# A change to a kernel

A Trainium2 kernel in raw Bass. Each change is traced through the code before it is run; then its result is given, and at the end why.

## The inputs

From the reference program:

~~~python
D_MODEL = 1024
BATCH = 1
SEQ = 256
DEPTH = 2
HEAD_DIM = 64
A_HEADS = 4
IDX_HEADS = 8
IDX_DIM = 64
DSA_TOPK_MAX = 256
DSA_IDX_SCALE = (IDX_HEADS ** -0.5) * (IDX_DIM ** -0.5)
B_HEADS = 4
MOBA_BLOCK = 256
MOBA_TOPK = 3
MOBA_Q_CHUNK = 64
C_HEADS = 8
Q_BLOCK = 128
D_FF = 2816
ROPE_THETA = 10000.0
RMS_EPS = 1e-6
A_WIDTH = A_HEADS * HEAD_DIM
B_WIDTH = B_HEADS * HEAD_DIM
C_WIDTH = C_HEADS * HEAD_DIM
MIX_WIDTH = A_WIDTH + B_WIDTH + C_WIDTH
IN_SIZES = (A_WIDTH, HEAD_DIM, HEAD_DIM, IDX_HEADS * IDX_DIM, IDX_DIM, IDX_HEADS,
            B_WIDTH, B_WIDTH, B_WIDTH,
            C_WIDTH, C_WIDTH, C_WIDTH, C_HEADS, C_WIDTH)
IN_WIDTH = sum(IN_SIZES)
CTX_LEN = 256
GRID_W = 64
N_EVEN = (DEPTH + 1) // 2
N_ODD = DEPTH // 2
EPS = 1e-6
ML_HEADS = 4
ML_DQK = 128
ML_DV = 128
ML_CHUNK = 64
ML_QK_W = ML_HEADS * ML_DQK
ML_W = ML_HEADS * ML_DV
ML_GATES = 4 * ML_HEADS
GLA_HEADS = 4
GLA_DK = 64
GLA_DV = 128
GLA_LR = 16
GLA_TAU = 16.0
GLA_CHUNK = 32
RW_HEAD = 64
def setup_inputs(seed=0):
    out = dict(first_inputs(seed))
    for name, value in second_inputs(seed + 1).items():
        if name != "x":
            out[name + "_2"] = value
    return out
def setup_inputs(seed=0):
    import zlib
    import numpy as np
    out = dict(_drawn_inputs(seed))
    spreads = {}
    factors = {'a_q_norm': 5.354,
     'a_k_norm': 4.771,
     'b_q_norm': 5.813,
     'b_k_norm': 6.247,
     'c_q_norm': 5.351,
     'c_k_norm': 4.983,
     'norm_g_2': 3.111,
     'ffn_conv_b_2': 8.0,
     'ev_conv_b_2': 200.0,
     'ev_gla_b_2': 5.902,
     'ev_head_g_2': 113.06,
     'rw_w1_2': 176.774,
     'rw_w2_2': 172.854,
     'rw_a0_2': 5.859,
     'rw_a1_2': 5.848,
     'rw_a2_2': 5.867,
     'rw_w0_2': 3.816}
    for name, (base, spread) in spreads.items():
        noise = np.random.default_rng([zlib.crc32(name.encode()), seed]).standard_normal(out[name].shape)
        drawn = base * np.exp(spread * noise) if base else spread * noise
        out[name] = jnp.asarray(drawn.astype(out[name].dtype))
    for name, factor in factors.items():
        out[name] = (out[name] * factor).astype(out[name].dtype)
    return out
~~~

## The kernel

This version passes the check below. Parts that the changes do not touch are left out, as marked.

~~~python
from contextlib import ExitStack
from collections import namedtuple
import numpy as np
import concourse.bass as bass
from concourse import mybir
F32 = mybir.dt.float32
F32R = mybir.dt.float32r
ALU = mybir.AluOpType
ACT = mybir.ActivationFunctionType
AX = mybir.AxisListType
E05 = float(np.exp(np.float64(-0.5)))
WS = 2048
# ... lines 13 to 15 left out
WHIGH = RING + NSLOT * WS
XHIGH = WHIGH + HIGHS * WS
# ... lines 18 to 23 left out
        for n, key in enumerate(keys):
# ... lines 25 to 42 left out
        self.eng, self.step, self.steps, self.before = eng, step, 0, None
# ... lines 44 to 55 left out
    def tt(self, o, a, b, op, then=None):
        self.turn()
        self.done(self.eng.tensor_tensor(o, a, b, op), then)
    def tsc(self, o, a, s1, s2, op0, op1, then=None):
# ... lines 60 to 64 left out
    def stt(self, o, a, s, b, op0, op1, then=None):
        self.turn()
        self.done(self.eng.scalar_tensor_tensor(out=o, in0=a, scalar=s, in1=b, op0=op0, op1=op1), then)
    def copy(self, o, i, then=None):
        self.turn()
        self.done(self.eng.tensor_copy(o, i), then)
    def red(self, o, i, op, then=None):
        self.turn()
        self.done(self.eng.tensor_reduce(o, i, AX.X, op), then)
    def peak(self, o, i, then=None):
        self.turn()
        self.done(self.eng.tensor_reduce(o, i, AX.X, ALU.max, negate=True), then)
    def recip(self, o, i, then=None):
        self.turn()
        self.done(self.eng.reciprocal(o, i), then)
    def fill(self, o, v, then=None):
        self.turn()
        self.done(self.eng.memset(o, v), then)
    def top8(self, o, i, then=None):
        self.turn()
        self.done(self.eng.max(o, i), then)
    def drop8(self, o, m8, i, v, then=None):
        self.turn()
        self.done(self.eng.match_replace(o, m8, i, v), then)
    def scan(self, o, a, b, init, op0, op1, then=None):
# ... lines 90 to 92 left out
    def act(self, o, i, f, then=None, bias=0.0, scale=1.0, total=None):
# ... lines 94 to 98 left out
    def copy(self, o, i, then=None, scale=1.0):
        self.turn()
        self.done(self.eng.activation(o, i, ACT.Copy, scale=scale), then)
class Pool(Line):
    def tt(self, o, a, b, op, then=None):
# ... lines 104 to 107 left out
        self.eng, self.taken = eng, [()] * 8
    def bank(self, b, *taken_by):
        for tick in self.taken[b]:
            self.eng.wait_ge(*tick)
        self.taken[b] = taken_by
    def mm(self, o, l, r, a, z, then=None):
        ins = self.eng.matmul(o, l, r, start=a, stop=z)
        if then is not None:
            ins.then_inc(*then.of.next(then.key))
    def tr(self, o, i, ident, then=None):
# ... lines 118 to 126 left out
def tile_plan(dr):
    plan = []
    def mod_tile(l, m):
        plan.append((("mod", l, m // 2, m % 2), dr["w_mod"][l, m // 2, m % 2], WS))
    def ffn_tiles(i, gu, dn, mod=None):
        for f in range(22):
            plan.append((("gu", i, f), gu[f], WS))
# ... lines 134 to 136 left out
        for n in range(2):
            for g in range(6):
                w = 512 * min(4, 22 - 4 * g)
                plan.append((("dn", i, n, g), dn[n, g][:, 0:w], w))
                if mod is not None and n == 0 and g < 2:
                    mod_tile(mod, 22 + g)
    for l in range(2):
        ffn_tiles(2 * l, dr["f1_gu"][l], dr["f1_dn"][l])
        for n in range(8):
            for g in range(2):
                w = 4 * (512 if n < 7 else 208)
                plan.append((("in", l, n, g), dr["w_in"][l, n, g][:, 0:w], w))
        for m in range(8 * l, 8 * l + 8):
            mod_tile(0, m)
        for g in (1, 0):
            for n in range(2):
                plan.append((("out", l, n, g), dr["w_out"][l, n, g], WS))
        ffn_tiles(2 * l + 1, dr["f2_gu"][l], dr["f2_dn"][l])
    for j in range(7):
        plan.append((("evf", j), dr["evf"][j], WS))
        for m in {5: (21, 22), 6: (23,)}.get(j, (16 + j,)):
            mod_tile(0, m)
    for n in range(5):
        for g in range(2):
            w = 4 * (512 if n < 4 else 16)
            plan.append((("evt", n, g), dr["evt"][n, g][:, 0:w], w))
            if n < 4:
                mod_tile(1, 2 * n + g)
    for n in range(2):
        for g in range(2):
            plan.append((("evo", n, g), dr["evo"][n, g], WS))
    ffn_tiles(4, dr["fu"][0], dr["fd"][0], 1)
    plan.append((("ra1",), dr["ra1"], 512))
    plan.append((("ra2",), dr["ra2"], 1024))
    for i in (1, 0, 2):
        for j in range(4):
            plan.append((("rkv", i, j), dr["rkvr"][i, j], WS))
            if i == 1 and j < 2:
                name = ("rw1", "rg1")[j]
# ... lines 176 to 185 stand in the diff
AFTER_SCAN = (("rwo", 0, 1), ("rwo", 1, 0), ("rwo", 1, 1))
SPLIT = ("gu", "dn", "in", "out", "evf", "evt", "evo")
RUNS = (("out", 0, 0, 1), ("out", 1, 0, 1), ("evo", 0, 0), ("gu", 5, 0))
def is_split(key):
    return key[0] in SPLIT and not (key[0:2] == ("gu", 5) and key[2] % 2)
def split_runs(keys):
    runs = [[]]
    for key in keys:
        if key[0] in SPLIT:
            if key in RUNS:
                runs.append([])
            runs[-1].append(key)
    return runs
def program(nc, dr, out):
    ctx = ExitStack()
    with ctx:
        def sb(name, shape):
            return ctx.enter_context(nc.sbuf_tensor(name, shape, F32))
        def sem(name):
            return ctx.enter_context(nc.semaphore(name))
        def signal(name, keys):
            return Signal(sem(name), keys)
        def in_turn(name, *parts):
            whole = signal(name, [(part, key) for part, keys in parts for key in keys])
            return [Part(whole, part) for part, _ in parts]
        psum = ctx.enter_context(nc.psum_tensor("psum", [128, 8, 512], F32))
        def bank(i):
            return psum[:, i, :]
        cst = sb("cst", [128, CN])
        prm = sb("prm", [128, PN])
        cx = sb("cx", [128, CXN])
        h = sb("h", [128, 2, 1024])
        hc = sb("hc", [128, 2, 1024])
        small = sb("small", [128, 256])
# ... lines 220 to 227 left out
        ring = at("ring", [128, NSLOT, WS], RING)
        ring_low = at("ring_low", [128, NSLOT, WS], RING, F32R)
        w_high = at("w_high", [128, HIGHS, WS], WHIGH, F32R)
# ... lines 231 to 253 left out
        plan = tile_plan(dr)
        width = {key: w for key, _, w in plan}
        runs = split_runs([key for key, _, _ in plan])
# ... lines 257 to 261 left out
        w_free = signal("w_free", [key for key, _, _ in plan])
# ... lines 263 to 265 left out
        for key, _, _ in plan:
# ... lines 267 to 274 left out
        def landed(key):
            return slot_in[slot_of[key]], slot_load[key]
        def raw(key):
            return ring[:, slot_of[key], 0:width[key]]
# ... lines 279 to 283 left out
        ld_cst, ld_prm, ld_cx, ld_x, ld_ctx = [sem("ld_" + n) for n in ("cst", "prm", "cx", "x", "ctx")]
# ... lines 285 to 288 left out
        def split_act(A, key):
# ... lines 290 to 292 left out
            se.wait_ge(*landed(key))
            A.copy(high(key), raw(key), w_hi(key))
        def split_dve(D, key):
            D.eng.wait_ge(*w_hi[key])
            D.tt(low(key), raw(key), high(key).bitcast(F32), ALU.subtract, w_lo(key))
# ... lines 298 to 306 left out
        def mms(T, specs, then=None):
            for n, (o, l, r, a, z) in enumerate(specs):
                T.mm(o, l, r, a, z, then if n == len(specs) - 1 else None)
        def trs(T, specs, then=None):
# ... lines 311 to 355 left out
        def nsmall(q):
            return nsm[NORMS.index(q) % 2]
        SOURCE = {("m", 0): ("f", 0), ("f", 1): ("m", 0), ("f", 2): ("f", 1), ("m", 1): ("f", 2), ("f", 3): ("m", 1),
                  ("e", 0): ("f", 3), ("c", 4, 1): ("e", 1), ("c", 4, 0): ("e", 0), ("r", 1): ("c", 4, 1),
                  ("r", 0): ("c", 4, 0), ("c", 5, 0): ("r", 0)}
        LAST = {("m", 0): ("dn", 0, 1, 5), ("f", 1): ("out", 0, 1, 0), ("f", 2): ("dn", 1, 1, 5),
                ("m", 1): ("dn", 2, 1, 5), ("f", 3): ("out", 1, 1, 0), ("e", 0): ("dn", 3, 1, 5), ("c", 4, 0): ("evo", 1, 1)}
        LATE_ACT = set(LAST.values())
        LATE_DVE = LATE_ACT | {("dn", i, 1, 4) for i in range(4)}
        def rows_ready(q, n, t):
            if q not in SOURCE:
                return (ld_x if q == ("f", 0) else ld_ctx), 16
            s = SOURCE[q]
            return h_ok[s, n, t] if s in STAGES else ga_ok[s, n]
        def norm_bank(q, k):
            return (0, 1, 4, 5)[k % 4] if q == ("e", 1) else k
        def norm_squares(A, q, n):
            src = src_of(q)[0]
            sm = nsmall(q)
            for t in range(2):
                A.eng.wait_ge(*rows_ready(q, n, t))
                A.act(scratch_of(q)[1], src[:, t, 512 * n:512 * n + 512], ACT.Square, sq_ok(q) if n and t else None,
                      scale=1.0 / 32, total=sm[:, 2 * n + t:2 * n + t + 1])
        def norm_root(A, q):
            sm = nsmall(q)
            A.eng.wait_ge(*ms_ok[q])
            A.act(sm[:, 16:18], sm[:, 16:18], ACT.Sqrt, rs_ok(q))
        def norm_act(A, q):
            src, scale, shift, c0, cols = src_of(q)
            se = A.eng
            if q not in RAW:
                A.act(nsmall(q)[:, 20:21], ident[:, 0:1], ACT.Sqrt)
                for n in range(2):
                    norm_squares(A, q, n)
# ... lines 390 to 395 stand in the diff
            for k in range(0, 8, 2 if q in RAW else 1):
                se.wait_ge(*xt_mm[q, k])
                o = to[:, k, c0:c0 + 256]
                p = bank(norm_bank(q, k))[:, 0:256]
                if shift is None:
                    A.act(o, p, ACT.Identity, xh_ok((q, k)), scale=scale(k))
                else:
                    A.act(o, p, ACT.Identity, xh_ok((q, k)), scale=scale(k), bias=shift(k))
            if q in LAST:
                split_on(split_act, A, LAST[q])
            if q == FFN1[0]:
                split_act(A, ("gu", 0, 1))
                split_act(A, ("gu", 0, 2))
                A.act(P("cc"), P("cc"), ACT.Silu, cc_ok(0))
        def norm_factors(D, q):
            ve = D.eng
            sm = nsmall(q)
            ve.wait_ge(*sq_ok[q])
            D.stt(sm[:, 8:10], sm[:, 0:2], 1e-6, sm[:, 2:4], ALU.add, ALU.add)
            D.recip(sm[:, 16:18], sm[:, 8:10], ms_ok(q))
            ve.wait_ge(*rs_ok[q])
            if q[-1] == 0 and q in (("e", 0), ("c", 4, 0)):
                ve.wait_ge(*xt_mm[q[:-1] + (1,), 7])
            for t in range(2):
                D.tsc(scratch_of(q)[0][:, t, :], ident, sm[:, 16 + t:17 + t], None, ALU.mult, None, xs_ok((q, t)))
        def norm_rows(D, q):
            src, scale, shift, c0, cols = src_of(q)
            for k in (1, 3, 5, 7):
                D.eng.wait_ge(*xt_mm[q, k])
                D.tsc(XT[:, k, c0:c0 + 256], bank(norm_bank(q, k))[:, 0:256], scale(k), shift(k), ALU.mult, ALU.add, xr_ok((q, k)))
        def norm_dve(D, q):
            src, scale, shift, c0, cols = src_of(q)
            ve = D.eng
# ... lines 429 to 434 stand in the diff
                lo = xl(cols)[:, k, c0:c0 + 256]
                p = bank(norm_bank(q, k))[:, 0:256]
                if shift is None:
                    D.stt(lo, p, scale(k), hi, ALU.mult, ALU.subtract, xl_ok((q, k)))
                else:
                    x = x_whole[:, k, :] if q == ("c", 5, 0) else ntmp[:, :]
                    D.tsc(x, p, scale(k), shift(k), ALU.mult, ALU.add)
                    D.tt(lo, x, hi, ALU.subtract, xl_ok((q, k)))
            if q in LAST:
                key = LAST[q]
                if key[0] == "dn":
                    split_on(split_dve, D, ("dn", key[1], 1, 4))
                split_on(split_dve, D, key)
            if q == FFN1[0]:
                split_dve(D, ("gu", 0, 1))
                split_dve(D, ("gu", 0, 2))
        def norm_pe(T, q):
            te = T.eng
            src = src_of(q)[0]
            for k in range(8):
                b = norm_bank(q, k)
                T.bank(b, (xr_ok if k % 2 else xh_ok)[q, k] if q in RAW else xl_ok[q, k])
                for t in range(2):
                    if k == 0:
                        te.wait_ge(*xs_ok[q, t])
                    T.mm(bank(b)[:, 128 * t:128 * t + 128], src[:, t, 128 * k:128 * k + 128], scratch_of(q)[0][:, t, :],
                         True, True, xt_mm((q, k)) if t else None)
        FFNS = range(6)
        gate_mm = signal("gate_mm", [(i, f) for i in FFNS for f in range(22)])
        down_mm = signal("down_mm", [(i, n, tb) for i in FFNS for n in range(2) for tb in range(3 if i == 4 else 1)])
        silu_ok = signal("silu_ok", [(i, f) for i in range(4) for f in range(22)])
        img_ok = signal("img_ok", [(i, f) for i in (4, 5) for f in range(22)])
        conv_ok = signal("conv_ok", [(i, f) for i in (4, 5) for f in range(22)])
# ... lines 468 to 500 left out
        def ffn_pe(T, i):
# ... lines 502 to 507 left out
            for f in range(22):
                key = ("gu", i, f)
                te.wait_ge(*(w_lo[key] if is_split(key) else landed(key)))
                wt = (high(key), low(key)) if is_split(key) else ()
                for half in range(2):
                    b = 2 * (f % 3) + half
                    T.bank(b, prod_ok[i, f] if half else (silu_ok[i, f] if i < 4 else img_ok[i, f]))
                    for k in range(8):
# ... lines 516 to 519 left out
                        if not wt:
                            T.mm(bank(b)[:, 0:tok], raw(key)[:, o:o + 128], x_whole[:, k, :], k == 0, k == 7,
# ... lines 522 to 533 left out
            for n in range(2):
                for g in range(6):
# ... lines 536 to 560 left out
                    if n and g == 0:
                        if i == 3:
                            norm_pe(T, ("e", 1))
                        elif i == 4:
                            gate_pe(T, ("c", 4, 1))
                            gate_pe(T, ("c", 4, 0))
                        elif i == 5:
                            gate_pe(T, ("c", 5, 0))
# ... lines 569 to 749 left out
        TWO = range(2)
# ... lines 751 to 773 left out
        HEADS = ([("a", i, 4 + i // 2, i % 2, 19, V0) for i in range(4)]
# ... lines 775 to 814 left out
        def mod_pe(T, l, n, g):
            place, spad, _ = spare_of(l, n)
# ... lines 817 to 821 left out
            T.eng.wait_ge(*landed(key))
            w = raw(key)
# ... lines 824 to 826 left out
        def mod_turn_pe(T, l, n):
            _, _, mrow = spare_of(l, n)
# ... lines 829 to 844 left out
        def mod_vectors(D, l, n):
            place, spad, _ = spare_of(l, n)
# ... lines 847 to 857 left out
        def mixer_pe(T, l):
# ... lines 859 to 883 left out
            for _ in behind:
# ... lines 885 to 962 left out
        def scores_pe(T, l, it):
# ... lines 964 to 972 left out
            for a, hd in enumerate(heads):
                _, _, qi, half, ki, _ = HEADS[hd]
# ... lines 975 to 1133 left out
        def mixer_dve(D, l):
# ... lines 1135 to 1144 left out
            for s in range(20):
                if s < 16:
                    scores_dve(D, l, s)
                for _ in range(2 if s < 6 else 1):
# ... lines 1149 to 1289 left out
        def gate_ready(q, n, j):
# ... lines 1291 to 1294 left out
            return (wo_d if j else wo_a)[n]
# ... lines 1296 to 1307 left out
        def gate_pe(T, q):
            dst, y, col, w, scr, sm, b = gate_of(q)
            T.eng.wait_ge(*md_ok[1 if q[0] == "r" or q[1] == 5 else 0, 1 if q[0] == "c" else 0])
            for n in TWO:
                T.bank(b + n, gd_ok[q, n])
                for k in range(4):
                    T.mm(bank(b + n)[:, 128 * k:128 * k + 128], mD[:, col, 4 * n + k, w:w + 1].to_broadcast([128, 128]),
                         ident, True, True, gb_mm((q, n)) if k == 3 else None)
# ... lines 1316 to 1341 left out
        FOUR = range(4)
# ... lines 1343 to 1442 left out
        def ev_pe(T):
# ... lines 1444 to 1500 left out
            for n in TWO:
                for g in TWO:
# ... lines 1503 to 1517 left out
                    if n and g == 0:
                        gate_pe(T, ("e", 1))
                        gate_pe(T, ("e", 0))
        def mlstm_pe(T):
# ... lines 1522 to 1547 left out
            for j, ph in STEPS:
                if j < 8 and ph == 0:
                    hd, z, _ = stage_of(j)
# ... lines 1551 to 1563 left out
                if 0 < j < 9 and ph == 3:
                    p = j - 1
                    hd, z, _ = stage_of(p)
# ... lines 1567 to 1632 left out
        def mlstm_dve(D):
# ... lines 1634 to 1653 left out
            for j, ph in STEPS:
# ... lines 1655 to 1669 left out
                if 0 < j < 9 and ph == 3:
                    p = j - 1
                    hd, z, _ = stage_of(p)
# ... lines 1673 to 2058 left out
        K, KK, AK = [wide[:, 12288 + 4096 * i:16384 + 4096 * i].rearrange("p (k t) -> p k t", k=8) for i in range(3)]
# ... lines 2060 to 2097 left out
        SATB, SRAB, SKA, SRH = [[blocks(2) for _ in TWO] for _ in range(4)]
        STFT, SIT, SUT, SLM, SJU = [[narrow() for _ in TWO] for _ in range(5)]
        SE13 = [unit(2).rearrange("p (k t) -> p k t", k=4) for _ in TWO]
        SAL, SBE, SE2, STD, SMT, SWW, SUS = [[blocks() for _ in TWO] for _ in range(7)]
# ... lines 2102 to 2154 left out
        yt2_mm, rg_mm, yg_ok = [signal(n, range(8)) for n in ("yt2_mm", "rg_mm", "yg_ok")]
        yc_ok = signal("yc_ok", range(8))
        NM, NV, NR = [x.rearrange("p (c k) -> p c k", c=4) for x in (small[:, 0:32], small[:, 32:64], small[:, 112:144])]
        wo_mm = signal("wo_mm", TWO)
        wo_a, wo_d = [signal(n, TWO) for n in ("wo_a", "wo_d")]
# ... lines 2160 to 2175 left out
        def decay_item_pe(T, z, tb, n, b):
            te = T.eng
            key = ("rw2", z)
            te.wait_ge(*landed(key))
            w = raw(key)
# ... lines 2181 to 2194 left out
        def scan_pe(T, g):
# ... lines 2196 to 2252 left out
            for n in ROUNDS:
# ... lines 2254 to 2260 left out
                    z, c = n // 8, chunk(n)
                    te.wait_ge(*lw_ok[z, 3, 1])
                    take((n, "cum"))
                    r = slice(64 * (c % 2), 64 * (c % 2) + 64)
                    o = scan_bank(g, (n, "cum")).rearrange("p (k t) -> p k t", k=4)
                    for a in FOUR:
                        for i in TWO:
                            f = 512 * g + 128 * a + 64 * i
                            T.mm(o[64 * i:64 * i + 64, a, :], LW[r, c // 2, f:f + 64], tri2[r, z, :], True, True,
                                 mm((n, "cum")) if a == 3 and i else None)
                if old:
                    te.wait_ge(*d_[m, "mt"])
                    if m % 8:
                        te.wait_ge(*d_[m - 1, "s"])
                        one((m, "w"), (mt, values), (SKA[g][:, m % 2], state))
                    else:
                        one((m, "w"), (mt, values))
                yield
                if old:
                    te.wait_ge(*a_[m, "w"])
                    te.wait_ge(*a_[m, "q4"])
                    one((m, "us"), (td, ww))
                yield
                if new:
                    te.wait_ge(*d_[n, "ak"])
                    attention32((n, "lta"), z, al, ka)
                if old:
                    te.wait_ge(*a_[m, "us"])
                    if late(m):
                        te.wait_ge(*d_[m, "rab"])
                        one((m, "y"), (SRAB[g][:, 1], values), (SRH[g][:, m % 2], state), (SRAB[g][:, 0], us))
                    if feeds(m):
                        te.wait_ge(*a_[m, "fab"])
# ... lines 2294 to 2301 stand in the diff
                    pair32((n, "n2"), (tt_, tf), (tf, tt_))
                yield
                if new:
                    te.wait_ge(*d_[n, "it"])
                    te.wait_ge(*a_[n, "n2"])
                    one32((n, "n3"), itt, uu)
                    one32((n, "n4"), uu, tq)
                yield
                if new:
                    te.wait_ge(*a_[n, "n4"])
                    te.wait_ge(*d_[n, "n3"])
                    one32((n, "p"), tq, SIT[g][:, 1])
                yield
                if new:
                    te.wait_ge(*d_[n, "p"])
                    one32((n, "f0"), tf, eye32)
                    te.wait_ge(*p_[n, "mj1"])
                    one32((n, "m2"), mj, tf)
                yield
                for lev in (2, 3):
                    if new:
                        te.wait_ge(*a_[n, f"m{lev}"])
                        pair32((n, f"q{lev}"), (uu, tt_), (tt_, uu))
                        if lev == 2:
                            te.wait_ge(*p_[n, "br"])
                            one((n, "mt"), (be, ka))
                        elif late(n):
                            pair((n, "rab"), (al, rh), (be, rh))
                    yield
                    if new:
                        te.wait_ge(*d_[n, f"q{lev}"])
                        if lev == 3:
                            te.wait_ge(*a_[n, "lta"])
                            across((n, "m4"), z, 1 - z, mj4, tf)
                        else:
                            te.wait_ge(*p_[n, "mj2"])
                            one32((n, "m3"), mj, tf)
                            if feeds(n):
                                pair((n, "fab"), (al, eye), (be, eye))
                    yield
                if new:
                    te.wait_ge(*a_[n, "m4"])
                    across((n, "q4"), 1 - z, z, u4, tt_)
                yield
        def turned_pe(T, k):
            g = k // 4
            w = raw(("rg2",))
            b = 4 * g + k % 2
            T.bank(b, yc_ok[k])
            T.eng.wait_ge(*onn_ok[g])
            for c in FOUR:
                for i in TWO:
                    p = slice(64 * i, 64 * i + 64)
                    T.mm(bank(b)[p, 64 * c:64 * c + 64], YZ[p, c, k, :], eye[p, :], True, True,
                         yt2_mm(k) if c == 3 and i else None)
            T.eng.wait_ge(*landed(("rg2",)))
            T.bank(b + 2, yg_ok[k])
            T.mm(bank(b + 2)[:, 0:256], w[:, 128 * k:128 * k + 128], GS, True, True,
                 w_free(("rg2",)) if k == 7 else rg_mm(k))
        def outputs_pe(T, g):
            yield from scan_pe(T, g)
# ... lines 2363 to 2368 stand in the diff
                yield
        def outputs_dve(D, g):
            yield from scan_dve(D, g)
            for k in range(4 * g, 4 * g + 4):
                y = KK[:, k, 0:256]
                D.eng.wait_ge(*yt2_mm[k])
                D.stt(y, bank(4 * g + k % 2)[:, 0:256], lx[:, 0, k:k + 1], BV[:, k, :], ALU.mult, ALU.add, yc_ok(k))
                D.eng.wait_ge(*(w_free[("rg2",)] if k == 7 else rg_mm[k]))
                D.tt(y, y, bank(4 * g + 2 + k % 2)[:, 0:256], ALU.mult, yg_ok(k))
                yield
        def scan_act(A, g):
            se = A.eng
            e13, e2, td, ww, us = [x[g] for x in (SE13, SE2, STD, SWW, SUS)]
            lt, mj4, u4 = SLM[g][:, 0], SJU[g][:, 0], SJU[g][:, 1]
            uu, tq = SUT[g][:, 0], SUT[g][:, 1]
            mm, a_, d_, p_ = sc_mm[g], sc_a[g], sc_d[g], sc_p[g]
            def take(o, key, scale=1.0):
                se.wait_ge(*mm[key])
                A.copy(o, single(g, key), a_(key), scale=scale)
            def take_both(o, key):
                se.wait_ge(*mm[key])
                A.copy(o, double(g, key), a_(key))
            def take32(o, key, scale=1.0):
                se.wait_ge(*mm[key])
                A.copy(o, narrow_single(g, key), a_(key), scale=scale)
            def take_half(o, p4, b, key, scale=1.0):
                for i in TWO:
                    A.copy(o[rows32(i, b)], p4[rows32(i, b)], a_(key) if i else None, scale=scale)
            for n in ROUNDS:
                new, old, m = n < 16, n > 0, n - 1
                z = n // 8
                if n == 8 and g == 0:
                    decay_act(A, 1)
                if new:
                    se.wait_ge(*mm[n, "cum"])
                    if old:
                        se.wait_ge(*d_[m, "pc"])
                        se.wait_ge(*p_[m, "br"])
                    b3 = scan_bank(g, (n, "cum")).rearrange("p (k t) -> p k t", k=4)
                    A.act(e13, b3, ACT.Exp, a_((n, "e13")))
                    A.act(e2, b3[:, :, 0:64], ACT.Exp, a_((n, "e2")), scale=-1.0)
                if old:
                    take(ww, (m, "w"))
                yield
                if old:
                    take(us, (m, "us"), -1.0)
                yield
                if new:
                    se.wait_ge(*d_[n, "tft"])
                    if old:
                        se.wait_ge(*p_[m, "mj2"])
                    p4 = scan_bank(g, (n, "lta"))[:, 0:384].rearrange("p (y k t) -> p y k t", y=3, k=4)
                    A.copy(lt, p4[:, 0])
                    take_half(mj4, p4[:, 2], z, (n, "lta"))
                if n == 16 and g == 0:
                    A.act(small[:, 216:217], ident[:, 0:1], ACT.Sqrt)
# ... lines 2425 to 2432 stand in the diff
                    se.wait_ge(*mm[n, "n2"])
                    A.copy(SUT[g], narrow_double(g, (n, "n2")), a_((n, "n2")))
                yield
                if new:
                    take32(tq, (n, "n4"))
                yield
                yield
                if new:
                    take32(STFT[g][:, 0], (n, "f0"))
                    take32(uu, (n, "m2"), -1.0)
                yield
                yield
                if new:
                    take32(uu, (n, "m3"), -1.0)
                    if feeds(n):
                        take_both(SATB[g], (n, "fab"))
                yield
                yield
                if new:
                    se.wait_ge(*mm[n, "m4"])
                    take_half(u4, narrow_single(g, (n, "m4")), 1 - z, (n, "m4"), -1.0)
                yield
                if new:
                    se.wait_ge(*mm[n, "q4"])
                    se.wait_ge(*d_[n, "td"])
                    take_half(td[:, :, 32 - 32 * z:64 - 32 * z], narrow_single(g, (n, "q4")), z, (n, "q4"))
                yield
        def scan_pool(G, g):
            ge = G.eng
            hs = slice(4 * g, 4 * g + 4)
            mm, a_, d_, p_ = sc_mm[g], sc_a[g], sc_d[g], sc_p[g]
            for n in ROUNDS:
                new = n < 16
                yield
# ... lines 2467 to 2494 left out
        def scan_dve(D, g):
# ... lines 2496 to 2501 left out
            for n in ROUNDS:
# ... lines 2503 to 2508 left out
                if new:
                    ve.wait_ge(*a_[n, "e2"])
                    D.tt(SAL[g], AK[:, hs, tok], e2, ALU.mult)
                    D.tt(SKA[g][:, n % 2], KK[:, hs, tok], e13[:, :, 64:128], ALU.mult, d_((n, "ak")))
                    D.copy(pc, e13[:, :, 0 if z else 63], d_((n, "pc")))
                yield
                if new:
                    ve.wait_ge(*mm[n, "lta"])
                    D.tt(tft, narrow_double(g, (n, "lta")), over(near[:, z:z + 2, :]), ALU.mult, d_((n, "tft")))
                    D.tt(it, PAIR, tft, ALU.subtract, d_((n, "it")))
                if old and late(m):
                    ve.wait_ge(*mm[m, "y"])
                    y = YZ[:, chunk(m) - 4, hs, :]
                    if m < 8:
                        D.copy(y, single(g, (m, "y")), d_((m, "y")))
                    else:
                        D.tt(y, y, single(g, (m, "y")), ALU.add, d_((m, "y")))
                if old and feeds(m):
                    ve.wait_ge(*mm[m, "s"])
                    po = bc(PC[:, 8 * (m % 2) + 4 * g:8 * (m % 2) + 4 * g + 4], 64)
                    if m % 8 == 0:
                        D.tt(s4, single(g, (m, "s")), po, ALU.mult, d_((m, "s")))
                    else:
                        D.tt(s4, s4, single(g, (m, "s")), ALU.add)
                        D.tt(s4, s4, po, ALU.mult, d_((m, "s")))
                yield
                if m >= 12:
                    c = chunk(m) - 4
                    y, s, a = YZ[:, c, hs, :], ntmp[:, :].rearrange("p (k v) -> p k v", k=4), NM[:, c, hs]
                    D.red(a, y, ALU.add)
                    D.stt(y, bc(a, 64), -1.0 / 64, y, ALU.mult, ALU.add)
                    D.tt(s, y, y, ALU.mult)
                    D.red(NV[:, c, hs], s, ALU.add)
                elif old and m < 8 and g == 0:
                    D.tsc(BV[:, m, :], BV[:, m, :], lx[:, 1, m:m + 1], None, ALU.add, None)
                if n == 16:
# ... lines 2545 to 2554 stand in the diff
                if new:
                    ve.wait_ge(*mm[n, "n3"])
                    D.tt(it[:, 1], it[:, 1], narrow_single(g, (n, "n3")), ALU.add, d_((n, "n3")))
                yield
                if new:
                    ve.wait_ge(*mm[n, "p"])
                    D.tt(tft[:, 1], it[:, 1], narrow_single(g, (n, "p")), ALU.add, d_((n, "p")))
                yield
                yield
                for lev in (2, 3):
                    if new:
                        ve.wait_ge(*mm[n, f"q{lev}"])
                        D.tt(tft, tft, narrow_double(g, (n, f"q{lev}")), ALU.add, d_((n, f"q{lev}")))
                        if lev == 3:
                            D.tt(STD[g].rearrange("p k (b t) -> p k b t", b=2),
                                 tft[:, 0].unsqueeze(2).to_broadcast([128, 4, 2, 32]), BLOCKS, ALU.mult, d_((n, "td")))
                        if lev == 2:
                            ve.wait_ge(*mm[n, "mt"])
                            D.tt(SMT[g], single(g, (n, "mt")), bm(ms[:, z, :], 4), ALU.mult, d_((n, "mt")))
                        elif late(n):
                            ve.wait_ge(*mm[n, "rab"])
                            D.tt(SRAB[g], double(g, (n, "rab")), mi[:, z, :].unsqueeze(1).unsqueeze(1).to_broadcast(
                                [128, 2, 4, 64]), ALU.mult, d_((n, "rab")))
                    yield
                    yield
                yield
        def lead(one, other):
            for _ in range(LEAD):
                next(one)
            both(one, other)
        def tile_done(i, k):
            return w_free["rkv", i, k // 2] if k % 2 else rw_mm["rkv"[i], k]
        def low_rank(T, i):
            name, rows, b = LOW[i]
            te = T.eng
            te.wait_ge(*landed((name,)))
            if i != 4:
                te.wait_ge(*mix_ok[i])
            w = raw((name,))
# ... lines 2594 to 2600 left out
        def feature(T, i, k, x, cols, taken):
            key = ("rkv", i, k // 2)
            T.eng.wait_ge(*landed(key))
            w = raw(key)
# ... lines 2605 to 2615 left out
        def rwkv_pe(T):
# ... lines 2617 to 2621 left out
            te.wait_ge(*landed(key))
            te.wait_ge(*rw_act["low", 4])
            w = raw(key)
# ... lines 2625 to 2627 left out
                T.mm(bank(b), w[0:64, 128 * k:128 * k + 128], TA[0:64, :], True, True,
                     w_free(key) if k == 7 else rw_mm(("a", k)))
            te.wait_ge(*mix_ok[2])
            for k in range(8):
                feature(T, 1, k, XM[1], 512, k_ok[k])
                if k > 1:
                    head_sums(T, k - 2)
                if k in BESIDE_KEYS:
                    low_rank(T, BESIDE_KEYS[k])
            for k in (6, 7):
                head_sums(T, k)
            te.wait_ge(*mix_ok[0])
            for k in range(8):
                feature(T, 0, k, XMH[1], 256, rw_dve["r", k] if k % 2 else rw_act["r", k])
                if k == 4:
                    te.wait_ge(*rq_ok[0])
                for j in (2 * k - 8, 2 * k - 7) if k > 3 else ():
                    T.bank(4 + j % 4, n4_ok[j])
                    for a in TWO:
                        T.mm(bank(4 + j % 4)[64 * a:64 * a + 64, :], ident[0:16, 2 * j + a:2 * j + a + 1].to_broadcast([16, 64]),
                             ROOTS, True, True, rw_mm(("kb", j)) if a else None)
            te.wait_ge(*mix_ok[3])
            for k in range(8):
                feature(T, 2, k, XM[1], 512, rw_dve["v", k] if k % 2 else rw_act["v", k])
            te.wait_ge(*rw_act["v", 6])
            te.wait_ge(*rw_dve["v", 7])
            for i, (tb, g) in enumerate(ITEMS):
                decay_item_pe(T, 0, tb, g, 4 + i % 4)
                T.bank(i % 2, rw_dve["vz", i], vz_a[i])
                trs(T, [(bank(i % 2)[:, 128 * a:128 * a + 128], VT[:, 4 * g + a, 128 * tb:128 * tb + 128]) for a in FOUR],
                    rw_mm(("vz", i)))
                T.bank(2 + i % 2, rw_dve["bv", i])
                te.wait_ge(*rw_dve["rk", i])
                T.mm(bank(2 + i % 2)[:, 0:256], bones, BV[:, i, :], True, True, rw_mm(("bv", i)))
# ... lines 2662 to 2685 stand in the diff
                if k % 2 == 0:
                    T.eng.wait_ge(*landed(key))
                w = raw(key)
                T.bank(k % 4, taken_a[k] if taken_a and k % 2 == 0 else taken_d[k])
                for c in range(8):
                    o = 256 * c + 128 * (k % 2)
                    T.mm(bank(k % 4)[:, 0:512 - lo], w[:, o:o + 128], x[:, c, lo:512], c == 0, c == 7,
                         None if c < 7 else w_free(key) if k % 2 else done(k // 2))
        def rwkv_act(A):
            se = A.eng
            A.act(nsmall(RAW[0])[:, 20:21], ident[:, 0:1], ACT.Sqrt)
            for n in TWO:
                norm_squares(A, RAW[0], n)
            norm_root(A, RAW[0])
            norm_squares(A, RAW[1], 0)
            norm_squares(A, RAW[1], 1)
            norm_root(A, RAW[1])
            norm_act(A, RAW[0])
            norm_act(A, RAW[1])
            low_act(A, 4)
            for k in range(8):
                se.wait_ge(*(w_free[("ra2",)] if k == 7 else rw_mm["a", k]))
                A.act(AK[:, k, :], bank(4 + k % 4), ACT.Sigmoid, rw_act(("a", k)), bias=P("a0")[:, k:k + 1])
            for k in range(8):
                se.wait_ge(*tile_done(1, k))
                A.act(KK[:, k, :], bank(k % 4), ACT.Identity, scale=kv[:, 0, k:k + 1])
                if k > 5:
                    se.wait_ge(*rw_mm["kk", k - 6])
                A.act(SQUARES[k % 6], bank(k % 4), ACT.Square, rw_act(("kk", k)), scale=kv[:, 0, k:k + 1])
                if k in BESIDE_KEYS:
                    low_act(A, BESIDE_KEYS[k])
            A.act(small[:, 216:217], ident[:, 0:1], ACT.Sqrt)
            se.wait_ge(*rw_mm["kk", 7])
# ... lines 2719 to 2731 left out
            se.wait_ge(*yg_ok[7])
            split_three(split_act, A, 4)
            for n in TWO:
                se.wait_ge(*wo_mm[n])
                A.copy(RYO[:, 0, 512 * n:512 * n + 512], bank(2 * n), wo_a(n))
# ... lines 2737 to 2760 left out
        def unit_keys(D, j):
            D.eng.wait_ge(*rw_mm["kb", j])
            D.tt(KK[:, j, :], KK[:, j, :], bank(4 + j % 4), ALU.mult)
            D.tt(AK[:, j, :], AK[:, j, :], KK[:, j, :], ALU.mult, n4_ok(j))
        def rwkv_dve(D):
# ... lines 2766 to 2813 left out
            mix(D, 3, XM[1])
            for k in (1, 3):
                receptance_block(D, k)
            for j in (0, 1):
                unit_keys(D, j)
            receptance_block(D, 5)
            for j in (2, 3, 4, 5):
                unit_keys(D, j)
            receptance_block(D, 7)
            for j in (6, 7):
                unit_keys(D, j)
            ve.wait_ge(*rw_act["r", 6])
            ve.wait_ge(*w_free[("rg1",)])
            for k in range(8):
                D.stt(BV[:, k, :], R[:, k, :], kv[:, 2, k:k + 1], K[:, k, 256:512], ALU.mult, ALU.mult, rw_dve(("rk", k)))
            for k in (1, 3, 5, 7):
                ve.wait_ge(*tile_done(2, k))
                D.copy(VT[:, k, :], bank(k % 4), rw_dve(("v", k)))
            for i in range(8):
                ve.wait_ge(*rw_mm["vz", i])
                value_rows(D, i, 1, rw_dve(("vz", i)))
                if i == 0:
                    ve.wait_ge(*rw_act["v", 6])
                ve.wait_ge(*rw_mm["bv", i])
                D.tt(BV[:, i, :], bank(2 + i % 2)[:, 0:256], VT[:, i, 256:512], ALU.mult, rw_dve(("bv", i)))
            lead(outputs_dve(D, 0), outputs_dve(D, 1))
            split_three(split_dve, D, 4)
            for n in TWO:
                ve.wait_ge(*w_free["rwo", n, 1])
                D.copy(RYO[:, 1, 512 * n:512 * n + 512], bank(2 * n + 1), wo_d(n))
                if n == 0:
                    gate_mult(D, ("r", 0), 0)
            gates_dve(D, GATES[4:5])
        block = ctx.enter_context(nc.Block())
# ... lines 2848 to 2855 stand in the diff
            mixer_pe(T, 0)
            ffn_pe(T, 1)
            ffn_pe(T, 2)
            mixer_pe(T, 1)
            ffn_pe(T, 3)
            ev_pe(T)
            ffn_pe(T, 4)
            rwkv_pe(T)
            ffn_pe(T, 5)
# ... lines 2865 to 2872 stand in the diff
            ffn_act(A, 1)
            ffn_act(A, 2)
            mixer_act(A, 1)
            ffn_act(A, 3)
            ev_act(A)
            ffn_act(A, 4)
            rwkv_act(A)
            ffn_act(A, 5)
# ... lines 2881 to 2887 stand in the diff
                D.tt(pick, pick, ident[:, i:i + 2], ALU.add)
            ffn_dve(D, 0)
            eng.wait_ge(ld_cx, 16)
            mixer_dve(D, 0)
            ffn_dve(D, 1)
            ffn_dve(D, 2)
            mixer_dve(D, 1)
            mod_final(D, 0, 0)
            ffn_dve(D, 3)
            ev_dve(D)
            ffn_dve(D, 4)
            rwkv_dve(D)
            ffn_dve(D, 5)
        @block.gpsimd
        def _(eng):
            G = Pool(eng, pool_step)
            for s in (ld_cst, ld_prm, ld_cx):
                eng.wait_ge(s, 16)
            eng.dma_start(gn, dr["hg"][0]).then_inc(ld_gain[0], 16)
            eng.wait_ge(*rope_ok[0, 0, 1])
            eng.dma_start(gn, dr["hg"][1]).then_inc(ld_gain[1], 16)
            eng.wait_ge(*h_ok[("m", 1), 1, 1])
            eng.dma_start(cx[:, 0:1152], dr["cxc"]).then_inc(ld_cxc, 16)
            eng.wait_ge(*ml_a["diag", 7])
            eng.wait_ge(*gl_d["cm", 3])
            eng.dma_start(cx[:, 0:CXB], dr["cxb"]).then_inc(ld_cxb, 16)
            lead(scan_pool(G, 0), scan_pool(G, 1))
        @block.sync
        def _(eng):
            eng.dma_start(cst[:, :], dr["cst"]).then_inc(ld_cst, 16)
            eng.dma_start(h[:, :, :], dr["x"]).then_inc(ld_x, 16)
            eng.dma_start(prm[:, :], dr["prm"]).then_inc(ld_prm, 16)
            for key, src, w in plan:
                if key == ("gu", 0, 3):
                    eng.dma_start(cx[:, 0:CXA], dr["cxa"]).then_inc(ld_cx, 16)
                if key == ("gu", 0, 5):
                    eng.dma_start(hc[:, :, :], dr["ctx"]).then_inc(ld_ctx, 16)
# ... lines 2925 to 2929 left out
                eng.dma_start(raw(key), src).then_inc(slot_in[slot_of[key]], 16)
# ... lines 2931 to 2963 left out
def tile_nk(w, widths, order=None):
    K, N = w.shape
# ... lines 2966 to 2976 left out
def tile_col(w, cb=128):
    K, N = w.shape
# ... lines 2979 to 3007 left out
def kernel(**inputs):
# ... lines 3009 to 3014 left out
    arrays, dr = {}, {}
    for name, v in a.items():
        arrays["in_" + name] = v
        dr[name] = nc.dram_tensor("in_" + name, v.shape, mybir.dt.from_np(v.dtype), kind="ExternalInput").ap()
    out = nc.dram_tensor("out_0", (128, 2, 1024), F32, kind="ExternalOutput").ap()
    program(nc, dr, out)
# ... lines 3021 to 3023 left out
def level_sums(i, j):
    out = []
    for z in range(2):
        def to(ref):
            return (i <= ref if z == 0 else i >= ref).astype(np.float64)
        out.append(to(j) - to(j // 8 * 8 + 4))
        for m in (8, 16, 32, 64):
            d = to(j) - to(j // (2 * m) * 2 * m + (m if z else m - 1))
            out.append(np.where((j % (2 * m) >= m) == (z == 0), d, -d))
# ... lines 3033 to 3076 left out
def more_layout(a, x):
# ... lines 3078 to 3095 left out
    a["rwo"] = tile_nk(x["rw_w_o_2"][0], [512] * 2)
# ... lines 3097 to 3124 left out
~~~

## The check

Each version is built for the chip and then run in the instruction-level simulator with its race detector on. The run must end, and the outputs must be finite and agree with the reference within bounds. A version can fail by a data race, a semaphore race, a deadlock, NaN or inf, wrong values, a read of memory that it has not written, or a refusal by the build. The simulator fills memory that was never written with NaN and refuses most reads of bytes that still belong to an earlier tile.

## Change 1, to the kernel above

~~~diff
--- before.py
+++ after.py
@@ -176,10 +176,10 @@
                 plan.append(((name,), dr[name], 1024))
     plan.append((("rw2", 0), dr["rw2"], WS))
     plan.append((("rw2", 1), dr["rw2"], WS))
+    plan.append((("rwo", 0, 0), dr["rwo"][0, 0], WS))
     plan.append((("rg2",), dr["rg2"], 1024))
-    for n in range(2):
-        for g in range(2):
-            plan.append((("rwo", n, g), dr["rwo"][n, g], WS))
+    for n, g in ((0, 1), (1, 0), (1, 1)):
+        plan.append((("rwo", n, g), dr["rwo"][n, g], WS))
     ffn_tiles(5, dr["fu"][1], dr["fd"][1])
     return plan
 HELD_OUT = {("rw2", 0): 3, ("rw2", 1): 4, ("rg2",): 3, ("rwo", 0, 0): 4}
@@ -390,6 +390,7 @@
                 norm_root(A, q)
             if q == FFN1[0]:
                 split_act(A, ("gu", 0, 0))
+                se.wait_ge(ld_prm, 16)
             to = XT if q in RAW else xh(cols)
             if shift is not None:
                 se.wait_ge(*md_ok[1 if q[0] == "r" or q[1] == 5 else 0, 1 if q[0] == "c" else 0])
@@ -429,6 +430,7 @@
             norm_factors(D, q)
             if q == FFN1[0]:
                 split_dve(D, ("gu", 0, 0))
+                ve.wait_ge(ld_prm, 16)
             for k in range(8):
                 ve.wait_ge(*xh_ok[q, k])
                 hi = xh(cols)[:, k, c0:c0 + 256].bitcast(F32)
@@ -2294,8 +2296,8 @@
                         one((m, "s"), (SATB[g][:, 1], values), (SATB[g][:, 0], us))
                 yield
                 if n == 16:
-                    yield
-                    yield
+                    for _ in range(5):
+                        yield
                     return
                 if new:
                     te.wait_ge(*d_[n, "tft"])
@@ -2363,6 +2365,8 @@
             for k in range(4 * g, 4 * g + 4):
                 turned_pe(T, k)
                 yield
+            if g == 0:
+                rows_out_pe(T, 0, 0)
         def outputs_act(A, g):
             yield from scan_act(A, g)
             for _ in FOUR:
@@ -2425,8 +2429,11 @@
                 yield
                 if n == 16:
                     yield
+                    yield
                     se.wait_ge(*on_ok[g])
                     A.act(NR[:, :, 4 * g:4 * g + 4], NR[:, :, 4 * g:4 * g + 4], ACT.Sqrt, onr_ok(g))
+                    yield
+                    yield
                     yield
                     return
                 if new:
@@ -2545,10 +2552,13 @@
                     D.tsc(NV[:, :, hs], NV[:, :, hs], 1.0 / 64, 64e-5, ALU.mult, ALU.add)
                     D.recip(NR[:, :, hs], NV[:, :, hs], on_ok(g))
                     yield
+                    yield
+                    yield
                     ve.wait_ge(*onr_ok[g])
                     for c in FOUR:
                         y = YZ[:, c, hs, :]
                         D.tt(y, y, bc(NR[:, c, hs], 64), ALU.mult, onn_ok(g) if c == 3 else None)
+                    yield
                     yield
                     return
                 yield
@@ -2662,24 +2672,26 @@
             te.wait_ge(*rw_dve["bv", 7])
             te.wait_ge(*vz_a[7])
             lead(outputs_pe(T, 0), outputs_pe(T, 1))
+            rows_out_pe(T, 0, 1)
             gate_pe(T, ("r", 0))
-            for n in TWO:
-                for g in TWO:
-                    key = ("rwo", n, g)
-                    te.wait_ge(*landed(key))
-                    w = raw(key)
-                    for tb in TWO:
-                        b = 2 * n + tb
-                        if g == 0:
-                            T.bank(b, wo_d[n] if tb else wo_a[n])
-                        for k in FOUR:
-                            if n == 0 and tb == 0:
-                                te.wait_ge(*yg_ok[4 * g + k])
-                            then = None
-                            if k == 3:
-                                then = w_free(key) if tb else wo_mm(n) if g else None
-                            T.mm(bank(b), KK[:, 4 * g + k, 128 * tb:128 * tb + 128], w[:, 512 * k:512 * k + 512],
-                                 g == 0 and k == 0, g == 1 and k == 3, then)
+            rows_out_pe(T, 1, 0)
+            rows_out_pe(T, 1, 1)
+        def rows_out_pe(T, n, g):
+            key = ("rwo", n, g)
+            T.eng.wait_ge(*landed(key))
+            w = raw(key)
+            for tb in TWO:
+                b = 2 * n + tb
+                if g == 0:
+                    T.bank(b, wo_d[n] if tb else wo_a[n])
+                for k in FOUR:
+                    if n == 0 and tb == 0:
+                        T.eng.wait_ge(*yg_ok[4 * g + k])
+                    then = None
+                    if k == 3:
+                        then = w_free(key) if tb else wo_mm(n) if g else None
+                    T.mm(bank(b), KK[:, 4 * g + k, 128 * tb:128 * tb + 128], w[:, 512 * k:512 * k + 512],
+                         g == 0 and k == 0, g == 1 and k == 3, then)
         def features(T, i, x, lo, done, taken_d, taken_a):
             for k in range(8):
                 key = ("rkv", i, k // 2)
@@ -2848,8 +2860,7 @@
         @block.tensor
         def _(eng):
             T = Tensor(eng)
-            for s in (ld_cst, ld_prm):
-                eng.wait_ge(s, 16)
+            eng.wait_ge(ld_cst, 16)
             ffn_pe(T, 0)
             eng.wait_ge(ld_cx, 16)
             eng.wait_ge(*cc_ok[0])
@@ -2865,8 +2876,7 @@
         @block.scalar
         def _(eng):
             A = Scalar(eng, act_step)
-            for s in (ld_cst, ld_prm):
-                eng.wait_ge(s, 16)
+            eng.wait_ge(ld_cst, 16)
             ffn_act(A, 0)
             eng.wait_ge(ld_cx, 16)
             mixer_act(A, 0)
@@ -2881,7 +2891,7 @@
         @block.vector
         def _(eng):
             D = Vector(eng, dve_step)
-            for s in (ld_cst, ld_prm, ld_x):
+            for s in (ld_cst, ld_x):
                 eng.wait_ge(s, 16)
             D.tt(pick, ident[:, 0:2], ident[:, 32:34], ALU.add)
             for i in (64, 96):
~~~

### Trace

1. The hunks in order.
 - Plan: `("rwo", 0, 0)` moves ahead of `("rg2",)`; the other three rwo tiles keep their order. Touches the order of DMAs and of `w_free` keys.
 - `norm_act`: an added `se.wait_ge(ld_prm, 16)` for `FFN1[0]`.
 - `norm_dve`: the same wait on Vector.
 - `scan_pe`, n == 16: two yields become five.
 - `outputs_pe`: group 0 ends with `rows_out_pe(T, 0, 0)`, banks 0 and 1.
 - `scan_act`, n == 16: one extra yield before `on_ok`, two after the Sqrt.
 - `scan_dve`, n == 16: two extra yields before `onr_ok`, one after.
 - `rwkv_pe`: the row products become `rows_out_pe`, with `gate_pe` between halves n = 0 and n = 1.
 - The three engine blocks lose their opening `ld_prm` wait.

2. Slots of the moved tile. `HELD_OUT` gives `("rw2", 0)` 3, `("rw2", 1)` 4, `("rg2",)` 3, `("rwo", 0, 0)` 4. On slot 3 the order is still rw2-0 then rg2; on slot 4 it is rw2-1 then rwo-00. The load counts at which these four tiles land on slots 3 and 4 therefore should not move, though the assigning lines 267 to 274 are left out. On the sync queue rg2 now stands behind rwo-00, which needs rw2-1 free. Can that circle? Both `rw2` tiles belong to `decay_item_pe`; z = 1 pairs with `decay_act(A, 1)` at n == 8. `turned_pe`, the printed reader of rg2, runs only after round 16. Nothing that frees rw2-1 needs rg2, so there is no cycle.

3. Order on `w_free`. It is one semaphore keyed by the plan, so increments must arrive in plan order: rw2-1, rwo-00, rg2, rwo-01, rwo-10, rwo-11. The increment for rg2 is in `turned_pe` at k == 7, in group 1; that for rwo-00 is at the end of group 0. Let group 0's turned k = 3 be step T. Its `rows_out_pe` runs on the resumption at T+1. Group 1 runs k = 7 at its own step T, when group 0 has been resumed LEAD more times. With LEAD at least 1 and group 0 resumed first in `both`, rwo-00 comes before rg2. The value of LEAD and the body of `both` are left out; the shape of `lead` says that group 0 is ahead. After that, `rows_out_pe(T, 0, 1)`, `(1, 0)`, `(1, 1)` follow plan order. The Trainium skill (TensorE: Matmul & The Clock Gate) has MATMULs start and complete in program order, so these counts climb as planned.

4. Yields at n == 16. PE: three in the round, then five, total eight. ACT: three, then yield, yield, Sqrt, yield, yield, yield, total eight. DVE: five in its tail too (three before `onr_ok`, two after). The old tails were 2, 2 and 2, so every generator grows by three. The printed DVE round shows 11 yields against 12 for PE and ACT; lines 2503 to 2508 precede the printed part and can hold the other. Whatever stands there, relative alignment is preserved.
 With that one yield, DVE makes the reciprocal in step 4, ACT waits `on_ok` in step 6, DVE waits `onr_ok` in step 7, and PE waits `onn_ok` in step 9. Each dependency points to an earlier step.

5. Does the new wait inside `rows_out_pe(T, 0, 0)` deadlock? It waits `yg_ok[0..3]`. DVE raises `yg_ok[3]` in group 0's step T after `yt2_mm[3]` and `rg_mm[3]`, both issued by PE at T. Between, DVE does group 1's step T-1-LEAD or so, whose PE work was issued earlier in PE's order. The tile's landing needs only rw2-1 free (step 2). PE stalls a little and proceeds.

6. Banks 0 and 1. `turned_pe` for k = 2 takes bank 0 with `T.bank(b, yc_ok[k])`, for k = 3 bank 1. `rows_out_pe` calls `T.bank(0, wo_a[0])`, which first waits the recorded `yc_ok[2]`, then bank 1 waits `yc_ok[3]`. So DVE has read both before they are overwritten.
 The sums stay open until `rows_out_pe(T, 0, 1)`. Could group 1 break them in between? Its `turned_pe` uses banks 4 + k % 2 and 6 + k % 2. Its scan banks come from `scan_bank(g, ...)`, a hidden line, but group 0's turned products already occupied banks 0 to 3 while group 1, behind by LEAD, was still scanning. The Trainium skill (PSUM — Partial Sum Buffer) confines a `first_mm` clear to its own 2 KiB bank, so banks 4 to 7 leave the partial sums alone.

7. `gate_pe` now falls between the halves. Its base bank comes from a left-out `gate_of`. If it were 0, `T.bank` would wait `wo_a[0]` and `wo_d[0]`: ACT raises the first after `wo_mm[0]`, DVE the second after `w_free["rwo", 0, 1]`, both already issued. If it were 2, bank 3 would need `gd_ok[q, 1]` before the n = 1 products, and DVE reaches the later gate work only after `w_free["rwo", 1, 1]`. That hazard existed identically when the gate stood before all four products, so the move does not create it. With base 4 or 6 the recorded ticks are group 1's `yc_ok` or `yg_ok`, already met.

8. Operands of the row products. `KK[:, 0:4, 0:256]` is written by DVE with `yg_ok(k)` and waited on in n = 0, tb = 0. The tb = 1 and n = 1 products follow on the same queue. `rows_out_pe(T, 0, 1)` waits `yg_ok[4..7]`. Start is at g = 0, k = 0 and stop at g = 1, k = 3, as before. `wo_mm(0)` fires in (0, 1) at tb = 0, `w_free` at tb = 1. ACT and DVE copies keep the same ticks. Freeing slot 4 earlier lets a later load in only after the last matmul reading it.

9. Removed `ld_prm` waits. ACT before its new wait: Sqrt on `ident`, squares of `h` under `rows_ready` (`ld_x`), the root, and the split of gu 0 0; no `P(...)` appears. `scale(k)` and `P("cc")` come after. DVE before its wait: `pick` from `ident`, `norm_factors` with `sm` and `ident`, the split; `scale(k)` comes after. Where `ident` lives is left out, and so is the opening of `ffn_act`; the retained `ld_cst` fits `ident` in `cst`.
 PE first multiplies `h` and scratch after `xs_ok`, which follows DVE's `ld_x` wait. A later PE wait is on `cc_ok`, raised by ACT past the new wait, so the DMA's landing is carried through. Suspicion closed for the printed lines.

10. Weighing: the riskiest new access is the early product into banks 0 and 1 from `KK[:, 0:4]`, closed by `yg_ok[4 * g + k]` and by the `yc_ok` ticks in `T.bank`; the riskiest count, `w_free`, is matched by the plan's new order. Hidden LEAD and the location of `ident` remain as residual risk. The forecast is that the version passes.

Verdict before the run: it passes the check (chance of passing: 87 in 100).

### Result

The version passed the check. It also gave the right result on a Trainium2 chip.

## Why change 1 passed

A near version deadlocked:

~~~text
DeadlockException: Deadlock detected!
simulate(): machine quiescent with 5 timeline(s) still parked — deadlock:
  Core 0: DVE waits for PE, PE waits for DVE.
  Core 0: DVE is stuck at I-37726 (EventSemaphore, just before kernel.py:67): yt2_mm (Sem234) is 4 and must be >= 5. PE I-25010 (Matmult, kernel.py:114) would add 1, but comes 8 instructions after I-25002, where PE is stuck; 3 more instructions would add to it.
  Core 0: PE is stuck at I-25002 (EventSemaphore, just before kernel.py:114): gd_ok (Sem180) is 8 and must be >= 9. DVE I-37763 (TensorTensor, kernel.py:58) would add 1, but comes 24 instructions after I-37726, where DVE is stuck; 3 more instructions would add to it.
[cut]
~~~

From that version to this one:

~~~diff
--- before.py
+++ after.py
@@ -2368,5 +2368,4 @@
             if g == 0:
                 rows_out_pe(T, 0, 0)
-                gate_pe(T, ("r", 0))
         def outputs_act(A, g):
             yield from scan_act(A, g)
@@ -2674,6 +2673,8 @@
             te.wait_ge(*vz_a[7])
             lead(outputs_pe(T, 0), outputs_pe(T, 1))
-            for n, g in ((0, 1), (1, 0), (1, 1)):
-                rows_out_pe(T, n, g)
+            rows_out_pe(T, 0, 1)
+            gate_pe(T, ("r", 0))
+            rows_out_pe(T, 1, 0)
+            rows_out_pe(T, 1, 1)
         def rows_out_pe(T, n, g):
             key = ("rwo", n, g)
~~~

The easiest break is where `gate_pe(T, ("r", 0))` stands. It calls `T.bank(b + n, gd_ok[q, n])`, so the next user of that bank on PE must wait for DVE's gate work. DVE reaches that work only after `lead(outputs_dve(D, 0), outputs_dve(D, 1))`.

In this version `gate_pe` follows `lead(outputs_pe(T, 0), outputs_pe(T, 1))`, so no `turned_pe` bank request comes after it.

The near version called it at the end of group 0, before group 1's turned products. PE stood at `gd_ok` 8, needing 9. DVE stood at `yt2_mm` 4, needing 5: the wait `D.eng.wait_ge(*yt2_mm[4])`. The missing increment was 8 PE instructions later, which fits the eight matmuls of `turned_pe(T, 4)`. The shared bank is therefore likely bank 4; `gate_of` is left out and the message names no bank. DVE's `gd_ok` increment lay 24 instructions past its own wait, which closes the cycle.

The rule comes from the code: `Tensor.bank` waits on every tick left by the bank's previous user. The message confirms it.

The early row product is safe from the same trap: banks 0 and 1 carry `yc_ok[2]` and `yc_ok[3]`, which DVE raises before it reaches group 1's `yt2_mm[4]` wait, and the `wo_a[0]` and `wo_d[0]` that it leaves there meet no `turned_pe` request of group 1, whose banks are 4 to 7.

The trace in hindsight. The forecast was right. Step 7 looked at the place that decided it: with base 4 or 6, a gate placed after both groups meets only ticks already raised, and no later `turned_pe` request meets the `gd_ok` tick that it leaves. Step 7 worked by cases because `gate_of` is left out; the near run makes base 4 likely. Steps 3 and 6 rested on the hidden LEAD, `both` and `scan_bank`. In the near run the gate preceded `turned_pe` for k = 4. Group 0 reaches it at T+1 and group 1 reaches k = 4 at T-3, so LEAD is likely at least 4, above the 1 that step 3 needs. Recounted: 8 yields in round 16 on PE and ACT (three, then a tail of five), and 11 printed DVE yields in a full round against 12. The pass settles for the checker the doubts over slots, `ident` and removed `ld_prm` waits.

To carry over. When a PSUM user that records a late consumer's tick is moved among interleaved generators, find the next request for the same bank on that queue. Check that the consumer can raise the tick without first needing work queued behind that request.
